# A change to a kernel

A Trainium2 kernel in Tile. Each change is traced through the code before it is run; then its result is given, and at the end why.

## The inputs

From the reference program:

~~~python
D_MODEL = 1024
BATCH = 1
SEQ = 1024
DEPTH = 1
DEC_BATCH = 8
DEC_SEQ = 1
PAST_LEN = 1024
PAGE_SIZE = 128
HEAD_DIM = 64
N_HEADS_A = D_MODEL // 128
N_KV_A = N_HEADS_A // 4
GROUP_A = N_HEADS_A // N_KV_A
CMP_BLK = 32
CMP_STRIDE = 16
SLC_BLK = 64
N_SEL = 16
WINDOW = 512
Q_BLOCK = 128
C_CONV = D_MODEL // 2
CONV_W = 31
N_MEM = 256
N_HEADS_M = 4
D_FF = ((8 * D_MODEL // 3 + 127) // 128) * 128
FFN_CONV_W = 3
ROPE_THETA = 500000.0
ROPE_DIM = HEAD_DIM // 4
EPS = 1e-6
BIG = 1e9
N_ROW_COMP = 4
Q_A_COLS = N_HEADS_A * HEAD_DIM
KV_A_COLS = 3 * 2 * N_KV_A * HEAD_DIM
GATE_A_COLS = 3 * N_HEADS_A
GLU_COLS = 2 * C_CONV
Q_M_COLS = N_HEADS_M * HEAD_DIM
MERGE_COLS = 3 * D_MODEL
IN_COLS = Q_A_COLS + KV_A_COLS + GATE_A_COLS + GLU_COLS + Q_M_COLS + MERGE_COLS
kernel_name = 'nsa_conformer_memory_hybrid_step'
~~~

The reference program's inputs, by name, type and shape:

~~~text
x_prompt: float32 [1, 1024, 1024]
x_sample: float32 [8, 1, 1024]
cache_nsa: float32 [1, 80, 128, 4, 2, 64]
cache_win: float32 [1, 8, 512, 2, 2, 64]
cache_conv: float32 [1, 8, 30, 512]
cache_ffn: float32 [1, 8, 2, 2816]
cache_mem: float32 [1, 8, 256, 2, 4, 64]
page_table: int32 [8, 8]
mem_prompt: float32 [1, 256, 1024]
norm_attn: float32 [1, 1024]
w_in: float32 [1, 1024, 5656]
q_norm: float32 [1, 64]
k_norm: float32 [1, 3, 64]
cmp_pe: float32 [1, 2, 32, 64]
w_cmp: float32 [1, 2, 32, 64, 64]
w_o_nsa: float32 [1, 512, 1024]
conv_w: float32 [1, 31, 512]
conv_b: float32 [1, 512]
conv_ln_g: float32 [1, 512]
conv_ln_b: float32 [1, 512]
w_o_conv: float32 [1, 512, 1024]
norm_mem: float32 [1, 1024]
w_mem_kv: float32 [1, 1024, 512]
mq_norm: float32 [1, 64]
mk_norm: float32 [1, 64]
w_o_mem: float32 [1, 256, 1024]
w_out: float32 [1, 1024, 1024]
norm_ffn: float32 [1, 1024]
w_ffn_up: float32 [1, 1024, 5632]
ffn_conv_w: float32 [1, 3, 2816]
ffn_conv_b: float32 [1, 2816]
w_ffn_down: float32 [1, 2816, 1024]
~~~

## The kernel

This version passes the check below. Parts that the changes do not touch are left out, as marked.

~~~python
import math
from contextlib import ExitStack
import concourse.bass as bass
import concourse.tile as tile
from concourse import mybir
F = mybir.dt.float32
R = mybir.dt.float32r
I32 = mybir.dt.int32
AF = mybir.ActivationFunctionType
OP = mybir.AluOpType
AX = mybir.AxisListType
PSUM = bass.MemoryType.PSUM
DRAM = bass.MemoryType.DRAM
T = 1032
TS = 1024
NB = 8
TW = 344
TH = 516
# ... lines 19 to 25 left out
for _n, _w in (("na", 8), ("nf", 8), ("nm", 8), ("qg", 1), ("kc", 1), ("ks", 1), ("kw", 1), ("mq", 1), ("mk", 1),
               ("cb", 4), ("lg", 4), ("lb", 4), ("fb", 22), ("cw", 4 * 31), ("fw", 22 * 3), ("pm", 1), ("vd", 1), ("hm", 1), ("hs", 1)):
    VEC[_n] = _off
# ... lines 29 to 34 left out
    pass
class Plan:
    LAT = {("PE", "ACT"): 200, ("PE", "DVE"): 290, ("ACT", "DVE"): 150, ("ACT", "PE"): 280, ("DVE", "PE"): 260,
           ("DVE", "ACT"): 180, ("POOL", "PE"): 240, ("ACT", "ACT"): 150, ("DVE", "DVE"): 125, ("POOL", "POOL"): 100,
# ... lines 39 to 45 stand in the diff
    def box(self, x):
        t, ap, off = x.tensor, x.ap, x.offset
        if bass.MemoryType.DRAM in str(x.space):
            return t.name, (0, 1, off, off + 1 + sum((n - 1) * abs(s) for s, n in ap)), None
        if t.name not in self.at:
            return t.name, (0, 128, 0, 512), None
        s0 = ap[0][0]
        start, end = self.at[t.name]
        p, f = off // s0, start + off % s0
        return "sbuf", (p, p + ap[0][1], f, f + 1 + sum((n - 1) * abs(s) for s, n in ap[1:])), (start, end, t.name)
    def touch(self, o, name, box, tile, write):
        t = tile if tile else (box[2], box[3], name)
        for part in range(t[0] // 512, (t[1] - 1) // 512 + 1):
            l = self.acc.setdefault((name, part), [])
            for b, q, w, u in l:
                if (write or w) and q is not o:
# ... lines 62 to 65 left out
                    if hit:
                        o.deps[q] = o.deps.get(q, False) or (w and not write)
# ... lines 68 to 71 left out
            l.append((box, o, write, t))
    def record(self, eng, method, f, a, k):
        o = Op()
        o.eng, o.fn, o.n, o.opt = eng, (lambda: f(*a, **k)), self.count, self.opt
        o.prio = self.count if self.prio is None else self.prio
        self.count += 1
        o.deps = {}
        outs = [a[0] if a else k["out"]]
        if "accum_out" in k:
            outs.append(k["accum_out"])
        if method == "tensor_tensor_reduce":
            outs.append(a[7])
        ins = [x for x in list(a[1:7]) + [v for n, v in k.items() if n not in ("out", "accum_out")] if self.is_ap(x)]
        if "in_offset" in k:
            ins.append(k["in_offset"].ap)
        for x in ins:
            self.touch(o, *self.box(x), False)
        for x in outs:
            self.touch(o, *self.box(x), True)
        if eng == "PE":
            self.touch(o, "group " + a[0].tensor.name, (0, 1, 0, 1), None, k.get("start", True))
# ... lines 93 to 102 stand in the diff
    @staticmethod
    def cost(eng, method, a, k, outs, ins):
        def size(x):
            return math.prod(x.shape[1:])
        n = max([size(x) for x in outs + ins if Plan.is_ap(x) and bass.MemoryType.DRAM not in str(x.space)] or [0])
        psum = any(bass.MemoryType.PSUM in str(x.space) for x in ins)
# ... lines 109 to 115 stand in the diff
            return max(107.0, c), min(0.0, c - 107.0)
        if eng == "ACT":
            return 0.8333 * n + (50.0 if psum else 92.0) + 95.0 * aps + (93.0 if "accum_out" in k else 0.0), 0
        if eng == "POOL":
# ... lines 120 to 172 stand in the diff
    def __getattr__(self, method):
        f = getattr(self._e, method)
        if not self._p.on:
            return f
        return lambda *a, **k: self._p.record(self._n, method, f, a, k)
class Arena:
    def __init__(self, nc, words, table):
        self.nc, self.table, self.live, self.count, self.at, self.twin = nc, table, {}, 0, {}, {}
        self.base = -(-nc.sbuf_base // 32) * 32
        nc.alloc_sbuf_tensor("slab", [128, words], F)
    def tensor(self, name, shape, dtype, word):
        self.count += 1
        x = self.nc.alloc_sbuf_tensor_at(f"{name}_{self.count}", list(shape), dtype, offset=self.base + 4 * word).ap()
        self.at[x.tensor.name] = (word, word + math.prod(shape[1:]))
        return x
    def plain(self, x):
        if x.tensor.name not in self.twin:
            self.twin[x.tensor.name] = self.tensor("plain", x.shape, F, self.at[x.tensor.name][0])
        return self.twin[x.tensor.name]
class Scope:
    def __init__(self, arena, name):
        self.arena, self.name, self.tiles, self.turn = arena, name, {}, {}
        self.at, self.end = arena.table[name]
        self.start = self.at
        for n, x in arena.live.items():
            assert self.end <= x.start or x.end <= self.start, (name, n)
        arena.live[name] = self
    def tile(self, shape, dtype, name, bufs=1):
        l = self.tiles.setdefault(name, [])
        i = self.turn.get(name, -1) + 1
        self.turn[name] = i
        if i < bufs:
            n = math.prod(shape[1:])
            s = self.at
            self.at += -(-n // 8) * 8
            assert self.at <= self.end, (self.name, self.at - self.start)
            x = self.arena.tensor(name, shape, dtype, s)
            l.append(x)
        return l[i % min(bufs, len(l))]
    def close(self):
        del self.arena.live[self.name]
class Banks:
# ... lines 215 to 217 left out
    def use(self, **names):
        self.names = {k: [self.all[i] for i in v] for k, v in names.items()}
    def __call__(self, name):
        i = self.turn.get(name, -1) + 1
# ... lines 222 to 233 left out
E0, LL = ('a', 'vp'), 'pp'
# ... lines 235 to 244 left out
WORDS = 53200
# ... lines 246 to 248 left out
LAY = {"cp": (0, 1496), "rp": (1496, 6616), "rw": (6616, 8152), "fs": (6616, 8152), "xb": (28792, 37048), "xt": (8152, 24664),
       "x4": (24664, 28792), "wp": (24664, 28792), "x2": (37048, 45304), "us": (45304, 47904), "wx": (47904, 52512),
       "v1": (52512, 53200), "fa": (37048, 42216), "g0a": (8152, 16408), "g0b": (28792, 37048), "g1a": (16408, 28792),
       "g1b": (50464, 52528), "ga": (43240, 45304), "acc": (37048, 43240), "acc0": (45824, 47904), "ra": (45304, 45824),
       "rb": (52528, 53200), "hpool": (8152, 25784), "yp": (8152, 24664),
       **{n: (25784 + a, 25784 + a + b) for n, (a, b) in _REL.items()}}
B4 = {'S': (4, 5, 6), 'PT': (2, 3, 1), 'PV': (7,), 'pj': (0,)}
# ... lines 256 to 262 stand in the diff
    dp = top.enter_context(tc.tile_pool(name="dp", bufs=1, space=DRAM))
    plan = Plan()
    arena = Arena(nc, WORDS, LAY)
    plan.at = arena.at
    bank = Banks(top.enter_context(tc.tile_pool(name="psum", bufs=1, space=PSUM)))
    bank.use(pj=(0, 1), tr=(2, 3), S=(4, 5), nn=(6,), sm=(7,))
    cp, rp, rw = [Scope(arena, n) for n in ("cp", "rp", "rw")]
    act, vec, pool, pe, sp = [Engine(plan, n, e) for n, e in (("ACT", nc.scalar), ("DVE", nc.vector), ("POOL", nc.gpsimd),
# ... lines 271 to 273 left out
    plan.on = True
    def table(name):
        plan.table("ACT", lambda: tc.keep_in_program_order(nc.scalar.preload_act_table_set(name)))
    def hi(e, out, in_, scale=None):
        if e == "a":
            act.activation(out, in_, AF.Copy, scale=1.0 if scale is None else scale)
        elif e == "p":
            pool.tensor_scalar(out, in_, 1.0 if scale is None else scale, 0.0, op0=OP.mult, op1=OP.add)
        elif scale is None:
            vec.tensor_copy(out, in_)
        else:
# ... lines 285 to 290 stand in the diff
    ident = cp.tile([128, 128], F, name="ident")
    vt = cp.tile([128, NVEC], F, name="vt")
    ones_f = cp.tile([128, 128], F, name="ones_f")
    bd_f = cp.tile([128, 128], F, name="bd_f")
# ... lines 295 to 302 left out
    def V(n, i=0):
        return vt[:, VEC[n] + i:VEC[n] + i + 1]
    specs = []
    def add_chunk(ap, n):
        ids = []
        for k0 in range(0, n, 4):
            m = min(4, n - k0)
            ids.append((len(specs), k0, m))
            specs.append((ap[:, k0:k0 + m], m))
        return ids
    LEAD = 3
    ws = {"dma": 0, "split": 0, "engines": E0, "lead": LEAD}
    wt_tiles, w_tiles = {}, {}
    def w_dma(i):
        ap, n = specs[i]
        t = rw.tile([128, 4, 128], F, name="wt", bufs=3)
        keep = plan.prio
        if plan.opt:
            plan.prio = ws.get("prio", 5e5)
        sp.dma_start(t[:, :n], ap)
        plan.prio = keep
        wt_tiles[i] = t
    def w_split(i):
        keep = plan.prio
        if plan.opt:
            plan.prio = ws.get("prio", 5e5)
# ... lines 329 to 336 left out
        plan.prio = keep
    def w_get(i):
# ... lines 339 to 344 left out
        while ws["dma"] < min(ws["split"] + 3, len(specs)):
            w_dma(ws["dma"])
            ws["dma"] += 1
        assert ws["split"] - i <= 5
        return w_tiles[i]
    def mm3(ps, wh, wl, xh, xl, start, stop, **k):
        pe.matmul(ps, wh, xh, start=start, stop=False, **k)
        pe.matmul(ps, wh, xl, start=False, stop=False, **k)
        pe.matmul(ps, wl, xh, start=False, stop=stop, **k)
    def unit(ids, ps, X, ks):
        c, nth = 0.0, 0
        for (i, k0, n) in ids:
# ... lines 357 to 360 left out
            for k in mine:
                xh, xl = X(k)
                mm3(ps, wh[:, k - k0], wl[:, k - k0], xh, xl, k == ks[0], k == ks[-1])
                c += 3 * (ps.shape[-1] / 2.4 + 3)
# ... lines 365 to 370 left out
    def rstd(ss, c, y0, ty, n):
        p = ss.shape[0]
        act.activation(y0, ss, AF.Ln, scale=c, bias=EPS)
        act.activation(y0, y0, AF.Exp, scale=-0.5)
        vec.scalar_tensor_tensor(ty, ss, EPS / c, y0, OP.add, OP.mult)
        vec.scalar_tensor_tensor(ty, ty, -0.5 * c, y0, OP.mult, OP.mult)
        vec.scalar_tensor_tensor(ty, ty, 1.5, y0, OP.add, OP.mult)
    hpool, ap_, xp_ = Scope(arena, "hpool"), Scope(arena, "ap"), Scope(arena, "x0")
    H = [(hpool.tile([128, 8, TW], R, name=f"hh{t}"), hpool.tile([128, 8, TW], R, name=f"hl{t}")) for t in range(3)]
    smp = hpool.tile([128, 10, NB], F, name="smp")
    qD = dp.tile([4, 128, T], F, name="qD")
# ... lines 382 to 393 stand in the diff
    order = ["a0", "a1", "mem0", "mem1", "mem2", "mem3", "a2", "b0", "b1", "b2", "a3", "b3", "qm0", "qm1", "q0", "q1", "q2", "q3", "kv2", "kv4", "kv0", "kv1", "kv3", "kv5"] + ["gm%d" % m for m in range(24)]
    def src(n):
        s = n.rstrip("0123456789")
        m = int(n[len(s):])
# ... lines 398 to 410 left out
    def load_n(t):
        x = xp_.tile([128, 3, 1024], F, name="xn", bufs=2)
        for i, (o, n) in enumerate(tiles[:3 if t < 3 else 2]):
# ... lines 414 to 423 left out
    def head_norm1(z, n, dim=128):
# ... lines 425 to 428 left out
        hi("p", sh[:dim, :n], sq[:dim, :n])
        lo("p", sl[:dim, :n], sq[:dim, :n], sh[:dim, :n])
        return sh, sl
    def head_norm2(z, n, shl, gain, out, dim=128):
# ... lines 433 to 436 left out
        ty = ap_.tile([128, TW], F, name="ty", bufs=2)
# ... lines 438 to 464 left out
    omT = bp.tile([128, 2, T], F, name="omT")
# ... lines 466 to 488 left out
    G = gp.tile([128, 4, 30 + T], F, name="G")
    CV = [gp.tile([128, T], F, name="CV")] + [G[:, c, 30:30 + T] for c in range(3)]
# ... lines 491 to 494 left out
    def conv(c):
        plan.opt, plan.prio = True, 8e5 + c
        acc = CV[c][:, 0:TS]
# ... lines 498 to 506 left out
        plan.opt, plan.prio = False, None
# ... lines 508 to 582 left out
    def flush():
        while later:
            later.pop(0)()
    def project(names, touter=False):
        seq = [(n, t) for t in range(3) for n in names] if touter else [(n, t) for n in names for t in range(3)]
# ... lines 588 to 618 left out
        ps = bank("pj")
# ... lines 620 to 634 left out
    def mem_attention():
# ... lines 636 to 658 left out
        def scores(h, ip):
            S = bank("S")
# ... lines 661 to 693 left out
        seq = [(h, ip) for h in range(4) for ip in range(4)]
        scores(*seq[0])
        yield 450.0
        for n, (h, ip) in enumerate(seq):
# ... lines 698 to 701 left out
            if n + 1 < len(seq):
                scores(*seq[n + 1])
                yield 450.0
            yield from values(h, ip)
    def conv_norm():
        sp.dma_start(d.o_convs, cst)
        for t in range(3):
            ss = bank("nn")
            for c in range(4):
                z = CV[c][:, tok(t)]
                sh = ap_.tile([128, TW], R, name="sqh", bufs=3)
                sl = ap_.tile([128, TW], R, name="sql", bufs=3)
                hi("a", sh, z)
                lo(LL[c % 2], sl, z, sh)
                pe.matmul(ss[:, :TW], ones, sh, start=(c == 0), stop=False)
                pe.matmul(ss[:, :TW], ones, sl, start=False, stop=(c == 3))
            for c in range(4):
                z = CV[c][:, tok(t)]
                vec.scalar_tensor_tensor(z, ss[:, :TW], -1.0 / 512, z, OP.mult, OP.add)
            ss = bank("nn")
            for c in range(4):
                sh, sl = head_norm1(CV[c][:, tok(t)], TW)
# ... lines 724 to 726 left out
            ty = ap_.tile([128, TW], F, name="ty", bufs=2)
            rstd(ss[:, :TW], 1.0 / 512, y0, ty, TW)
            for c in range(4):
                z = CV[c][:, tok(t)]
# ... lines 731 to 737 stand in the diff
        ap_.close()
    sc = {}
    KCF = VCF = None
    kcb = cp.tile([64, 4], F, name="kcb")
    idx = hpool.tile([128, NB], I32, name="idx")
    def page_index():
        p1 = bp.tile([128, NB], I32, name="pt1")
        sp.dma_start(p1, d.pt)
        vec.tensor_scalar(idx, p1, 16.0, V("pm"), op0=OP.mult, op1=OP.add)
    def gather(out, src_, b):
        pool.indirect_dma_start(out=out.rearrange("p r c -> p (r c)"), out_offset=None, in_=src_, in_offset=bass.IndirectOffsetOnAxis(ap=idx[:, b:b + 1], axis=0))
    def compress():
        kp = Scope(arena, "kc")
        wch, wcl, rtp = [], [], []
        for c in range(2):
# ... lines 753 to 756 left out
            hi("p", h, w)
            lo("p", l, w, h)
            wch.append(h)
            wcl.append(l)
            rf = kp.tile([128, TS], F, name="rf", bufs=1)
            sp.dma_start(rf, kvD[4 + c, :, 0:TS])
            rtp.append((kp.tile([128, 8, 256], R, name=f"rth{c}"), kp.tile([128, 8, 256], R, name=f"rtl{c}")))
            for par in range(2):
                for g in range(2):
                    i_ = rf[g * 64:(g + 1) * 64].rearrange("p (n l r) -> p n l r", l=8, r=2)[:, :, :, par]
                    hh, ll = (rtp[c][x][par * 64:(par + 1) * 64, :, g * 64:(g + 1) * 64].rearrange("p l n -> p n l") for x in range(2))
                    hi("a", hh, i_)
                    z = kp.tile([128, 64, 8], F, name="rfz", bufs=1)
                    act.activation(z[par * 64:(par + 1) * 64], i_, AF.Copy)
                    lo("v", ll, z[par * 64:(par + 1) * 64], hh)
            pq = kp.tile([128, 8, 2], F, name="pq", bufs=2)
            sp.dma_start(pq, d.pe[c])
            hi("p", rtp[c][0][:, :, 128:130], pq)
            lo("p", rtp[c][1][:, :, 128:130], pq, rtp[c][0][:, :, 128:130])
        raw = {}
        def load(b):
            r = kp.tile([128, 8, 256], F, name="raw", bufs=2)
# ... lines 779 to 827 left out
    def decode_prep():
# ... lines 829 to 881 left out
        for i in range(4):
# ... lines 883 to 885 left out
            s1 = kp.tile([64, 288], R, name="ks1", bufs=2)
# ... lines 887 to 893 left out
            ty = kp.tile([64, 288], F, name="kty", bufs=2)
# ... lines 895 to 901 left out
        vec.tensor_tensor(KCF, KCF, sw, op=OP.add)
# ... lines 903 to 928 left out
        S = bank("S")
# ... lines 930 to 978 left out
    def decode():
# ... lines 980 to 987 left out
        raw = {}
# ... lines 989 to 1014 left out
        S = [bank("S"), bank("S"),
             bank("nn")]
        Sm = bank("sm")
        for b in range(NB):
            rs, rw, rm = raw.pop((0, b))
            for n, src_ in enumerate((rs[:, 0:4], rs[:, 4:8], rw, rm.rearrange("p c n -> p (c n)"))):
                kh = kp.tile([128, 512], R, name="kth", bufs=TB)
                kl = kp.tile([128, 512], R, name="ktl", bufs=TB)
                if n < 2:
# ... lines 1024 to 1026 left out
                    src_ = tr
# ... lines 1028 to 1062 left out
        P = kp.tile([128, 12, NB, 16], R, name="dP")
# ... lines 1064 to 1086 left out
        for b in range(NB):
            rs, rw, rm = raw.pop((1, b))
            vS = kp.tile([128, 12, 2, 128], R, name="vS", bufs=VB)
            vM = kp.tile([128, 2, 2, 256], R, name="vM", bufs=VB)
            for i_, o in ((rs, vS[:, 0:8]), (rw.rearrange("p (t c) -> p t c", c=128), vS[:, 8:12]), (rm, vM)):
                hi(VH, o[:, :, 0], i_)
                lo(VL, o[:, :, 1], i_, o[:, :, 0])
            load_next()
            pv = bank("S")
            for t in range(12):
                pe.matmul(pv[0:16, 0:256], P[:, t, b], vS[:, t].rearrange("p x e -> p (x e)"), start=(t == 0), stop=False)
# ... lines 1098 to 1105 left out
            act.activation(zs, pv[0:16, 0:256].rearrange("p (x e) -> p x e", x=2), AF.Copy)
            act.activation(zm, pm[0:8].rearrange("p (x c e) -> p x c e", x=2, c=2), AF.Copy)
# ... lines 1108 to 1113 left out
        os_ = oS.rearrange("p b h -> p (b h)")
        vec.tensor_tensor(os_, os_, oB[:, 0:64], op=OP.add)
        i_ = oB[:, 64:128].rearrange("p (b c h) -> p b c h", c=2, h=4)
# ... lines 1117 to 1123 stand in the diff
        page_index()
        plan.opt, plan.prio = True, 9e5
        for b in range(NB):
            sp.dma_start(d.o_wins[b, 0:511], d.cw[b, 1:512])
        for m in range(GM1):
            gates(m)
        plan.opt, plan.prio = False, None
# ... lines 1131 to 1134 left out
        kcp = sc["kcp"] = Scope(arena, "kcp")
# ... lines 1136 to 1140 left out
    ws["engines"] = ("a", "v")
# ... lines 1142 to 1145 left out
    bp.close()
    oD = dp.tile([4, 128, T], F, name="oD")
    q4 = Scope(arena, "q4")
# ... lines 1149 to 1156 left out
    bank.use(**B4)
# ... lines 1158 to 1200 left out
    def unit4(g, i, hp, br):
# ... lines 1202 to 1205 left out
        P = q4.tile([128, 2, 1024 if br == "s" else 704], F, name="P" + br, bufs=2)
        st = q4.tile([128, 24], F, name="st", bufs=6)
        h = 4 * g + 2 * hp
        late = plan.prio
        plan.prio = late - AH
        for hh in range(2):
            q = qs[:, hh, i * 128:(i + 1) * 128]
            pieces = [(0, n)] if n <= 512 else [(0, n - 512), (n - 512, 512)]
            for x, (c, m) in enumerate(pieces):
                S = bank("S")
# ... lines 1216 to 1226 left out
        if br == "w":
            S = bank("S")
# ... lines 1229 to 1236 left out
        ns = 2 if br == "s" else 4
# ... lines 1238 to 1247 left out
        plan.prio = late
# ... lines 1249 to 1254 left out
        for x, grp in enumerate(groups):
# ... lines 1256 to 1274 left out
            for y, kt in enumerate(grp):
                v = VCP[:, g] if kt == "c" else VN[g, bi][:, k0 // 128 + kt]
                first = br == "w" and x == 0 and y == 0
# ... lines 1278 to 1289 left out
    plan.opt, plan.prio = True, 9e5
    ws["engines"] = W4
    ws["prio"] = FP
    for m in range(GM1, 24):
        gates(m)
    plan.opt, plan.prio = False, None
# ... lines 1296 to 1299 left out
    for c in range(4):
# ... lines 1301 to 1303 left out
        sp.dma_start(oD[c, :, TS:T], oz[:, c])
# ... lines 1305 to 1308 left out
    p0 = plan.count + 1000.0
    for n, (g, i, hp, br) in enumerate(keys4):
        if (i, br) == (ORD[3], "w"):
            plan.prio = p0 + n + BP
            if hp == 0:
                build_q(g, 1)
            elif g == 0:
                build_q(1, 0)
        if (g, i, hp, br) == (1, ORD[0], 0, "w"):
            plan.prio = p0 + n - 6.0
            build_k(1, 1)
            build_k(1, 0)
        plan.prio = p0 + n
        unit4(g, i, hp, br)
    plan.prio = None
    q4.close()
    e1, ep = Scope(arena, "e1"), Scope(arena, "ep")
    table("sigmoid_and_others")
# ... lines 1327 to 1334 stand in the diff
            for t in range(3):
                sg = ep.tile([128, TW], F, name="sg5", bufs=2)
                act.activation(sg, f[:, tok(t)], AF.Sigmoid)
                vec.tensor_tensor(f[:, tok(t)], f[:, tok(t)], sg, op=OP.mult)
        hi("a", X[0], f)
        lo("v", X[1], f, X[0])
    ep.close()
    ws["engines"] = ("p", "v")
    ws.pop("prio")
    hpool.close()
    bank.use(pj=(0, 1, 2, 3, 4, 5), ss=(6, 7))
    yp, gp5 = Scope(arena, "yp"), Scope(arena, "gp5")
# ... lines 1347 to 1349 left out
    branches = ((1, oC, 0, range(0, 4)), (2, oM, 4, range(4, 6)), (0, oN, 6, range(6, 10)))
# ... lines 1351 to 1357 left out
    for n, (m, (br, X, k0, ks)) in enumerate(seq5):
        if n + 1 < len(seq5):
            gate_load(seq5[n + 1][0], seq5[n + 1][1][0])
        g = gq.pop((m, br))
        act.activation(g, g, AF.Sigmoid)
        for t in range(3):
            ps = pj()
            drain(unit(wo_ids[m], ps[:, :TW], lambda k: (X[0][:, k - k0, tok(t)], X[1][:, k - k0, tok(t)]), ks))
# ... lines 1366 to 1369 left out
            else:
# ... lines 1371 to 1374 left out
                if br == 0:
                    hi("a", Y[0][:, m, tok(t)], yf)
                    lo("v", Y[1][:, m, tok(t)], yf, Y[0][:, m, tok(t)])
    gp5.close()
    e1.close()
    xs, wp, xb, us, wx, v1 = [Scope(arena, n) for n in ("x2", "wp", "xb", "us", "wx", "v1")]
    X2 = [xs.tile([128, 8, TH], F, name=f"x2{h}") for h in range(2)]
    for h in range(2):
        for q in range(2):
            sp.dma_start(X2[h][:, 4 * q:4 * q + 4], d.xT[h, :, 4 * q:4 * q + 4])
    table("natural_log_exp_and_others")
# ... lines 1386 to 1403 stand in the diff
        del defer[:]
        for f in old:
            f()
    norm0 = []
    for h in range(2):
        ss = [bank("ss") for x in range(2)]
        for m in range(8):
            for x in range(2):
                ps = pj()
                cols = slice(h * TH + x * TP_, h * TH + (x + 1) * TP_)
                drain(unit(wout_ids[h][m], ps[:, :TP_], lambda k: (Y[0][:, k, cols], Y[1][:, k, cols]), range(8)))
                run_defer()
                z = X2[h][:, m, pieces[x]]
                vec.tensor_tensor(z, z, ps[:, :TP_], op=OP.add)
                sq = wp.tile([128, TP_], F, name="sq_", bufs=3)
                sh = wp.tile([128, TP_], R, name="sqh_", bufs=3)
                sl = wp.tile([128, TP_], R, name="sql_", bufs=3)
                act.activation(sq, z, AF.Square)
                hi("p", sh, sq)
                lo("v", sl, sq, sh)
                def sums(m=m, ss=ss[x], sh=sh, sl=sl):
# ... lines 1425 to 1431 stand in the diff
        if h == 0:
# ... lines 1433 to 1458 stand in the diff
        if u[0] == "d":
            c0, nc_ = dgroups[u[1]]
            t = rawt[n % 2][:, :nc_ * 256].rearrange("p (c m) -> p c m", m=256)
            sp.dma_start(t, d.wdn[u[2]][:, c0:c0 + nc_])
# ... lines 1463 to 1466 left out
        for i in range(2):
            t = rawt[(2 * n + i) % 4].rearrange("p (c m) -> p c m", m=128)
            sp.dma_start(t, d.wup[(22 if u[0] == "v" else 0) + 2 * u[1] + i])
# ... lines 1470 to 1489 stand in the diff
            add(r[0, 1], r[0, 1], r[0, 0], OP.subtract)
        src_ = {"1": r[0, 0], "2": r[0, 1], "6": r[0, 0], "5": s1, "3": r[0, 1], "7": r[1, 0], "4": r[1, 1]}[p]
        if units[n][0] == "d":
            i = wst["slot"]
            wst["slot"] += 1
            i, q = i // 2, i % 2 * 2
        else:
            i, q = wst["slot"] // 2, 0
            wst["slot"] += 2
# ... lines 1499 to 1506 stand in the diff
        while wst["prep"] < min(j + lead + 1, len(seq)):
            w_prep(wst["prep"])
            wst["prep"] += 1
        wh, wl = w_tiles.pop(("s", j))
        k = wh.shape[1]
        if p == "1":
            bk[n] = {b: [bank(b) for _ in range(2)] for b in "ABC"}
        ps = bk[n][{"1": "A", "6": "A", "7": "A", "4": "A", "5": "B", "3": "B", "2": "C"}[p]]
# ... lines 1515 to 1521 left out
    bank.use(A=(0, 1, 2, 3), B=(4, 5), C=(6, 7))
    fs = Scope(arena, "fs")
    FS = fs.tile([128, 22, NB, 3], F, name="FS")
# ... lines 1525 to 1531 stand in the diff
        a = fa.tile([128, T], F, name="ua", bufs=4)
        w = [V("fw", c * 3 + k) for k in range(3)]
        vec.tensor_scalar(a[:, 0:TS], u[:, 2:2 + TS], w[2], V("fb", c), op0=OP.mult, op1=OP.add)
        vec.scalar_tensor_tensor(a[:, 0:TS], u[:, 1:1 + TS], w[1], a[:, 0:TS], OP.mult, OP.add)
        vec.scalar_tensor_tensor(a[:, 0:TS], u[:, 0:TS], w[0], a[:, 0:TS], OP.mult, OP.add)
        vec.tensor_copy(FS[:, c, :, 2], u[:, 2 + TS:2 + T])
        vec.tensor_copy(UO[:, c], u[:, TS:TS + 2])
        s3 = fs.tile([128, NB, 3], F, name="s3", bufs=2)
        wv = vt[:, VEC["fw"] + c * 3:VEC["fw"] + c * 3 + 3]
        vec.tensor_tensor(s3, FS[:, c], wv[:, None, :].to_broadcast([128, NB, 3]), op=OP.mult)
        vec.tensor_reduce(a[:, TS:T], s3, AX.X, OP.add)
        vec.tensor_scalar(a[:, TS:T], a[:, TS:T], V("fb", c), None, op0=OP.add)
        act.activation(a, a, AF.Gelu_apprx_tanh)
        gA[c] = a
    def up_product(j):
        n, p = seq[j]
        kind, pr = units[n]
        for x, ps in product(j, XB, UPL):
            def out(i, h):
# ... lines 1551 to 1618 stand in the diff
        s_.close()
    wx.close()
    S_ = {n: Scope(arena, n) for n in ("g0a", "g0b", "g1a", "g1b", "fs", "acc", "acc0", "ra", "rb")}
    rB = S_["g0b"].tile([128, 2, T], F, name="rB")
    tmp = S_["fs"].tile([128, 2, TH], F, name="tmp")
# ... lines 1624 to 1632 stand in the diff
        z = {(i, h): (rA, rB)[i][:, :k, h * TH:(h + 1) * TH] for i in range(2) for h in range(2)}
# ... lines 1634 to 1658 stand in the diff
    for g in range(len(dgroups)):
        if g + 1 < len(dgroups):
            g_load(g + 1, 0)
            g_load(g + 1, 1)
        for p in range(4):
            if p == 1 and g + 1 < len(dgroups):
                g_prep(g + 1)
            for _ in range(7):
                P = seq[j][1]
# ... lines 1668 to 1676 stand in the diff
                j += 1
            if g == RG:
                for m in range(2 * p, 2 * p + 2):
# ... lines 1680 to 1687 stand in the diff
                        y = slice(h * TH, (h + 1) * TH)
# ... lines 1689 to 1695 stand in the diff
    "o_mem": (4, 128, 256),
}
def _constants():
# ... lines 1699 to 1702 left out
    def rope(pos):
        ang = pos.astype(f)[None, :] * inv[:, None]
        C = np.ones((64, len(pos)), f)
        S = np.zeros((64, len(pos)), f)
# ... lines 1707 to 1710 left out
    C, S = rope(np.concatenate([np.arange(1024), np.full(8, 1024)]))
    c["ropeC"], c["ropeS"] = np.concatenate([C, C]), np.concatenate([S, S])
    end = np.arange(64) * 16 + 31
    C, S = rope(end)
# ... lines 1715 to 1722 left out
    c["mc"] = np.where((end[None, None, :] <= q) & (np.arange(64) < 63)[None, None, :], f(0), big)
# ... lines 1724 to 1818 left out
    for n, shape in _OUTS.items():
        setattr(d, n, nc.dram_tensor(n, shape, F, kind="ExternalOutput").ap())
# ... lines 1821 to 1829 left out
~~~

## The check

Each version is built for the chip and then run in the instruction-level simulator with its race detector on. The run must end, and the outputs must be finite and agree with the reference within bounds. A version can fail by a data race, a semaphore race, a deadlock, NaN or inf, wrong values, a read of memory that it has not written, or a refusal by the build. The simulator fills memory that was never written with NaN and refuses most reads of bytes that still belong to an earlier tile. Tile gives a tile its slot at its first write; tiles of one tag take their slots in the order in which the code first writes them, while other ready work may be reordered; a deadlock over slots is found when the kernel is built.

## Change 1, to the kernel above

~~~diff
--- before.py
+++ after.py
@@ -39,7 +39,7 @@
            ("PE", "PE"): 0}
     def __init__(self):
         self.on, self.opt, self.prio, self.count = False, False, None, 0
-        self.acc, self.new, self.wait, self.free, self.floor, self.done = {}, [], {}, {}, 0.0, []
+        self.acc, self.new, self.wait, self.free, self.done = {}, [], {}, {}, []
     @staticmethod
     def is_ap(x):
         return hasattr(x, "tensor") and hasattr(x, "ap")
@@ -93,10 +93,17 @@
         if method == "activation" and a[2] not in (AF.Copy, AF.Square):
             self.touch(o, "table", (0, 1, 0, 1), None, False)
         o.ns, o.lat = self.cost(eng, method, a, k, outs, ins)
+        o.alts = None
         self.new.append(o)
+        return o, outs, ins
+    def record_any(self, forms):
+        o, outs, ins = self.record(*forms[0])
+        o.alts = {}
+        for eng, method, f, a, k in forms:
+            o.alts[eng] = ((lambda f=f, a=a, k=k: f(*a, **k)),) + self.cost(eng, method, a, k, outs, ins)
     def table(self, eng, fn):
         o = Op()
-        o.eng, o.fn, o.n, o.opt, o.prio, o.deps, o.ns, o.lat = eng, fn, self.count, False, self.count, {}, 1300.0, 0
+        o.eng, o.fn, o.n, o.opt, o.prio, o.deps, o.ns, o.lat, o.alts = eng, fn, self.count, False, self.count, {}, 1300.0, 0, None
         self.count += 1
         self.touch(o, "table", (0, 1, 0, 1), None, True)
         self.new.append(o)
@@ -109,7 +116,7 @@
         aps = sum(1 for x in ins if size(x) == 1 and n > 1)
         if "dma" in method:
             x = outs[0]
-            return (1040.0, 3000) if eng == "POOL" else (60.0 + math.prod(x.shape) * 4 / 180.0, 2000)
+            return (1040.0, 3000) if eng == "POOL" else (max(500.0, math.prod(x.shape) / 89.0), 2000)
         if eng == "PE":
             c = size(outs[0]) * (2 if method == "transpose" else 1 if a[1].dtype == R else 4)
             c = c / 2.4 + 3.0
@@ -120,53 +127,58 @@
             return (2.1 * n + 150.0 if method == "tensor_tensor" else 0.8333 * n + 161.0 + 83.0 * aps), 0
         two = method in ("tensor_copy", "tensor_scalar", "memset") and not psum
         return (0.52 if two else 1.0417) * n + 69.0 + 61.0 * aps, 0
-    def flush(self, rest=False):
-        done, users, left = self.wait, {}, 0
-        cand = {}
+    def flush(self):
+        users, heaps, n = {}, {}, 0
         for o in self.new:
-            o.left, o.ready = 0, 0.0 if o.opt else self.floor
-            for q, raw in o.deps.items():
-                if q.__dict__.get("end") is None:
-                    users.setdefault(q, []).append((o, raw))
-                    q.__dict__.setdefault("users", []).append((o, raw))
-                    o.left += 1
-                else:
-                    o.ready = max(o.ready, self.after(q, o, raw))
+            o.left = len(o.deps)
+            for q in o.deps:
+                users.setdefault(q, []).append(o)
             if not o.left:
-                self.wait.setdefault(o.eng, []).append(o)
-        self.pending = getattr(self, "pending", 0) + sum(1 for o in self.new if not o.opt)
-        self.rest = getattr(self, "rest", 0) + sum(1 for o in self.new if o.opt)
-        self.new = []
-        while self.pending or (rest and self.rest):
+                self.enter(o)
+        n = len(self.new)
+        while n:
             best = None
             for e, l in self.wait.items():
+                f = self.free.get(e, 0.0)
+                l = [o for o in l if o.alts is None or self.first(e, o)]
                 if not l:
                     continue
-                f = self.free.get(e, 0.0)
-                t = max(f, min(o.ready for o in l))
-                o = min((o for o in l if o.ready <= t + SLK[e]), key=lambda o: (o.prio, o.n))
-                t = max(f, o.ready)
+                t = max(f, min(o.ready[e] for o in l))
+                o = min((o for o in l if o.ready[e] <= t + SLK[e]), key=lambda o: (o.prio, o.n))
+                t = max(f, o.ready[e])
                 if best is None or t < best[0]:
-                    best = (t, o)
-            t, o = best
-            self.wait[o.eng].remove(o)
+                    best = (t, o, e)
+            t, o, e = best
+            for x in (o.alts or (e,)):
+                self.wait[x].remove(o)
+            if o.alts:
+                o.eng, (o.fn, o.ns, o.lat) = e, o.alts[e]
             self.done.append(o)
-            o.end = self.free[o.eng] = t + o.ns
+            o.end = self.free[e] = t + o.ns
             o.fn()
-            if o.opt:
-                self.rest -= 1
-            else:
-                self.pending -= 1
-                self.floor = max(self.floor, o.end + 300.0)
-            for u, raw in o.__dict__.pop("users", ()):
-                u.ready = max(u.ready, self.after(o, u, raw))
+            n -= 1
+            for u in users.pop(o, ()):
                 u.left -= 1
                 if not u.left:
-                    self.wait.setdefault(u.eng, []).append(u)
-    def after(self, q, o, raw):
-        if q.eng == o.eng and not raw:
+                    self.enter(u)
+    def enter(self, o):
+        o.ready = {e: max([self.after(q, e, raw) for q, raw in o.deps.items()] or [0.0]) for e in (o.alts or (o.eng,))}
+        for e in o.ready:
+            self.wait.setdefault(e, []).append(o)
+    def first(self, e, o):
+        end = max(self.free.get(e, 0.0), o.ready[e]) + o.alts[e][1]
+        for x in o.alts:
+            if x != e:
+                t = max(self.free.get(x, 0.0), o.ready[x])
+                t += sum(q.alts[x][1] if q.alts else q.ns for q in self.wait[x]
+                         if q is not o and (q.prio, q.n) < (o.prio, o.n) and q.ready[x] <= t)
+                if t + o.alts[x][1] < end:
+                    return False
+        return True
+    def after(self, q, e, raw):
+        if q.eng == e and not raw:
             return q.end
-        return q.end + q.lat + self.LAT.get((q.eng, o.eng), 200)
+        return q.end + q.lat + self.LAT.get((q.eng, e), 200)
 class Engine:
     def __init__(self, plan, name, eng):
         self._p, self._n, self._e = plan, name, eng
@@ -256,7 +268,7 @@
 FP, GSB, OTB, CVP = 0.0, 3, 4, 8e5
 AH, BP = 2.5, 4.0
 SLK = {'PE': 30.0, 'ACT': 60.0, 'DVE': 60.0, 'POOL': 60.0, 'SP': 60.0}
-NH, NL, NA, UH, UL, US, VM7, GH, GL, GS, UPL, DNL, RG = "a", "vp", "v", "a", "vvp", "vp", "ppp", "a", "vp", "v", 3, 7, 2
+HE, LE, UPL, DNL, RG = "ap", "vp", 3, 8, 2
 ORD = (7, 6, 5, 4, 3, 2, 1, 0)
 RB, RW, TB, VB, KH = 3, 3, 2, 2, 'p'
 def _body(tc, nc, d, top):
@@ -285,6 +297,20 @@
             vec.tensor_scalar(out, in_, scale, None, op0=OP.mult)
     def lo(e, out, in_, h):
         (vec if e == "v" else pool).tensor_tensor(out, in_, h.bitcast(F), op=OP.subtract)
+    def either(*forms):
+        plan.record_any([(e._n, m, getattr(e._e, m), a, k) for e, m, a, k in forms])
+    def hi_(out, in_, engines="ap"):
+        f = {"a": (act, "activation", (out, in_, AF.Copy), dict(scale=1.0)),
+             "p": (pool, "tensor_scalar", (out, in_, 1.0, 0.0), dict(op0=OP.mult, op1=OP.add)),
+             "v": (vec, "tensor_copy", (out, in_), {})}
+        either(*[f[e] for e in engines])
+    def two_(out, x, y, op, engines="vp"):
+        either(*[({"v": vec, "p": pool}[e], "tensor_tensor", (out, x, y), dict(op=op)) for e in engines])
+    def lo_(out, in_, h, engines="vp"):
+        two_(out, in_, h.bitcast(F), OP.subtract, engines)
+    def split_(h, l, x):
+        hi_(h, x, HE)
+        lo_(l, x, h, LE)
     def halves2(z, x, f):
         act.activation(z, f, AF.Copy, scale=V("hs"))
         vec.scalar_tensor_tensor(x, f, V("hm"), z.bitcast(F), OP.mult, OP.add)
@@ -382,12 +408,12 @@
     kvD = dp.tile([6, 128, T], F, name="kvD")
     qmD = dp.tile([2, 128, T], F, name="qmD")
     kmD = dp.tile([2, 128, 256], F, name="kmD")
-    cnD = dp.tile([128, 4, T], F, name="cnD")
-    omD = dp.tile([128, 2, T], F, name="omD")
+    cnD = dp.tile([4, 128, T], F, name="cnD")
+    omD = dp.tile([2, 128, T], F, name="omD")
     gaD = dp.tile([24, T], F, name="gaD")
     gmD = dp.tile([24, 128, T], F, name="gmD")
-    xD = dp.tile([128, 8, T], F, name="xD")
-    gD = dp.tile([128, 22, T], F, name="gD")
+    xD = dp.tile([2, 8, 128, TH], F, name="xD")
+    gD = dp.tile([22, 128, T], F, name="gD")
     chunks = {}
     for m in range(4):
         chunks["a%d" % m] = None
@@ -731,7 +757,7 @@
                 vec.scalar_tensor_tensor(z, z, V("lg", c), ty, OP.mult, OP.mult)
                 vec.tensor_scalar(z, z, V("lb", c), None, op0=OP.add)
         for c in range(4):
-            sp.dma_start(cnD[:, c], CV[c])
+            sp.dma_start(cnD[c], CV[c])
         mp.close()
         vm.close()
         gp.close()
@@ -1117,7 +1143,7 @@
         for c in range(2):
             for par in range(2):
                 vec.tensor_copy(omT[par * 64:(par + 1) * 64, c, TS:T], i_[par * 64:(par + 1) * 64, :, c, 2 * c + par])
-        sp.dma_start(omD, omT)
+        sp.dma_start(omD.rearrange("c p t -> p c t"), omT)
         kp.close()
         sc["dq"].close()
     def side():
@@ -1327,8 +1353,8 @@
     oC = [e1.tile([128, 4, T], R, name=f"oC{x}") for x in range(2)]
     oM = [e1.tile([128, 2, T], R, name=f"oM{x}") for x in range(2)]
     oN = [e1.tile([128, 4, T], R, name=f"oN{x}") for x in range(2)]
-    for x, (X, src_) in enumerate([((oC[0][:, c], oC[1][:, c]), cnD[:, c]) for c in range(4)] +
-                                   [((oM[0][:, c], oM[1][:, c]), omD[:, c]) for c in range(2)] + [((oN[0][:, c], oN[1][:, c]), oD[c]) for c in range(4)]):
+    for x, (X, src_) in enumerate([((oC[0][:, c], oC[1][:, c]), cnD[c]) for c in range(4)] +
+                                   [((oM[0][:, c], oM[1][:, c]), omD[c]) for c in range(2)] + [((oN[0][:, c], oN[1][:, c]), oD[c]) for c in range(4)]):
         f = ep.tile([128, T], F, name="ld5", bufs=3)
         sp.dma_start(f, src_)
         if x < 4:
@@ -1386,18 +1412,17 @@
     pieces = [slice(x * TP_, (x + 1) * TP_) for x in range(2)]
     XB = {n: [xb.tile([128, 4, TH], R, name=f"B{n}{x}") for x in "hl"] for n in "12"}
     defer = []
-    def split(X, z, n, k):
-        hi(NH[k % len(NH)], X[0][n], z)
-        lo(NL[k % len(NL)], X[1][n], z, X[0][n])
+    def split(X, z, n):
+        split_(X[0][n], X[1][n], z)
     def ffn_rstd(ss):
         y0 = wp.tile([128, TH], F, name="y0_")
         ty = wp.tile([128, TH], F, name="ty_")
         for x in range(2):
             rstd(ss[x][:, :TP_], 1.0 / 1024, y0[:, pieces[x]], ty[:, pieces[x]], TP_)
         return ty
-    def ffn_z(h, k, ty, e="v"):
+    def ffn_z(h, k, ty):
         z = X2[h][:, k]
-        (vec if e == "v" else pool).scalar_tensor_tensor(z, z, V("nf", k), ty, OP.mult, OP.mult)
+        vec.scalar_tensor_tensor(z, z, V("nf", k), ty, OP.mult, OP.mult)
         return z
     def run_defer():
         old = list(defer)
@@ -1425,7 +1450,11 @@
                     pe.matmul(ss[:, :TP_], ones, sh, start=(m == 0), stop=False)
                     pe.matmul(ss[:, :TP_], ones, sl, start=False, stop=(m == 7))
                 defer.append(sums)
-            sp.dma_start(xD[:, m, h * TH:(h + 1) * TH], X2[h][:, m])
+            sp.dma_start(xD[h, m], X2[h][:, m])
+            if h:
+                act.activation(X2[1][:, m], X2[1][:, m], AF.Copy, scale=V("nf", m))
+                if m > 3:
+                    two_(X2[1][:, m - 4], X2[1][:, m], X2[1][:, m - 4], OP.subtract)
             if norm0:
                 norm0.pop(0)()
         run_defer()
@@ -1433,26 +1462,26 @@
             ty0 = ffn_rstd(ss)
             for k in range(8):
                 def one(k=k):
-                    split(XB["12"[k // 4]], ffn_z(0, k, ty0), (slice(None), k % 4), k)
+                    split(XB["12"[k // 4]], ffn_z(0, k, ty0), (slice(None), k % 4))
                 norm0.append(one)
     yp.close()
     rw.close()
     xt = Scope(arena, "xt")
-    for n in "6537":
+    for n in "6753":
         XB[n] = [xt.tile([128, 4, TH], R, name=f"B{n}{x}") for x in "hl"]
-    t2_ = us.tile([128, TH], F, name="t2")
+    t2_ = arena.tensor("t2", [128, 4, TH], F, arena.at[XB["3"][1].tensor.name][0])
     uS = [us.tile([128, 2 + T], F, name=f"uS{i}") for i in range(2)]
     ty1 = ffn_rstd(ss)
-    wst = {"raw": 0, "prep": 0, "slot": 0, "n": 0}
+    wst = {"raw": 0, "prep": 0, "slot": 0}
     raws, slot = {}, {}
-    s1t = wx.tile([128, 512], F, name="s1")
+    s1t = [wx.tile([128, 512], F, name="s1"), us.tile([128, 512], F, name="s1")]
     rawt = [wx.tile([128, 1024], F, name=f"raw{i}") for i in range(4)]
     NU = 22
     units = [("u", p) if v == 0 else ("v", p) for p in range(11) for v in range(2)]
     dgroups = [(0, 4), (4, 4), (8, 4), (12, 4), (16, 4), (20, 2)]
     units += [("d", j, p) for j in range(len(dgroups)) for p in range(4)]
-    PR = "1265374"
-    seq = [(0, "1"), (0, "2"), (1, "1"), (1, "2")] + [(0, p) for p in PR[2:]] + [(1, p) for p in PR[2:]]
+    PR = "1267453"
+    seq = [(n, p) for n in range(2) for p in "12"] + [(0, "6"), (1, "6")] + [(n, p) for n in range(2) for p in PR[3:]]
     seq += [(n, p) for n in range(2, len(units)) for p in PR]
     def raw_load(n):
         u = units[n]
@@ -1470,20 +1499,19 @@
             for j in range(2):
                 raws[n][i, j] = t[:, 4 * j:4 * j + 4]
     def add(out, x, y, op):
-        e = US[wst["n"] % len(US)]
-        wst["n"] += 1
-        (vec if e == "v" else pool).tensor_tensor(out, x, y, op=op)
+        two_(out, x, y, op)
     def w_prep(j):
         n, p = seq[j]
         if n not in raws:
             raw_load(n)
         r = raws[n]
         k = r[0, 0].shape[1]
-        s1 = s1t[:, :k * 128].rearrange("p (c m) -> p c m", m=128)
+        s1 = (s1t[n % 2] if n < NU else s1t[0][:, n % 2 * 256:])[:, :k * 128].rearrange("p (c m) -> p c m", m=128)
         if p == "6":
             add(s1, r[1, 0], r[1, 1], OP.add)
             add(r[1, 0], r[0, 0], r[1, 0], OP.subtract)
             add(r[0, 0], s1, r[0, 0], OP.subtract)
+        elif p == "7":
             if n + 1 < len(units) and n + 1 not in raws:
                 raw_load(n + 1)
         elif p == "3":
@@ -1499,8 +1527,7 @@
         if i not in slot:
             slot[i] = [rp.tile([128, 4, 128], R, name=nm, bufs=5) for nm in ("wh", "wl")]
         h, l = [x[:, q:q + k] for x in slot[i]]
-        hi(UH[j % len(UH)], h, src_)
-        lo(UL[j % len(UL)], l, src_, h)
+        split_(h, l, src_)
         w_tiles["s", j] = (h, l)
     def product(j, B, lead):
         n, p = seq[j]
@@ -1525,7 +1552,7 @@
     UO = fs.tile([128, 22, 2], F, name="UO")
     sp.dma_start(FS, d.cffn)
     v11 = v1.tile([128, TH], F, name="v11")
-    vS = {(0, 0): v11}
+    vS = {(0, 0): v11, (0, 1): fs.tile([128, TH], F, name="v12")}
     gA = {}
     def take_u(c, i):
         u = uS[i]
@@ -1551,68 +1578,73 @@
                 if kind == "u":
                     return uS[i][:, 2 + h * TH + x * TP_:2 + h * TH + (x + 1) * TP_]
                 return vS[i, h][:, pieces[x]]
-            if p in "165":
-                act.activation(out(*{"1": (0, 0), "6": (0, 1), "5": (1, 1)}[p]), ps, AF.Copy)
-            elif p in "237":
-                o = out(*{"2": (0, 0), "3": (0, 1), "7": (1, 1)}[p])
+            if p in "167":
+                act.activation(out(*{"1": (0, 0), "6": (0, 1), "7": (1, 1)}[p]), ps, AF.Copy)
+            elif p in "235":
+                o = out(*{"2": (0, 0), "3": (0, 1), "5": (1, 1)}[p])
                 vec.tensor_tensor(o, o, ps, op=OP.add)
             elif kind == "u":
                 act.activation(out(1, 0), ps, AF.Copy)
             else:
                 a = gA[2 * pr + 1][:, pieces[x]]
                 vec.tensor_tensor(a, a, ps, op=OP.mult)
-        if kind == "u" and p in "34":
-            take_u(2 * pr + (p == "4"), int(p == "4"))
+        if kind == "u" and p in "35":
+            take_u(2 * pr + (p == "5"), int(p == "5"))
         if kind == "v":
-            for q, i, h in (("3", 0, 0), ("3", 0, 1), ("7", 1, 1)):
+            for q, i, h in (("3", 0, 0), ("3", 0, 1), ("5", 1, 1)):
                 if p == q:
                     a = gA[2 * pr + i][:, h * TH:(h + 1) * TH]
-                    (vec if VM7[i + h] == "v" else pool).tensor_tensor(a, a, vS[i, h], op=OP.mult)
-            if p in "34":
-                c = 2 * pr + (p == "4")
-                sp.dma_start(gD[:, c], gA[c])
+                    two_(a, a, vS[i, h], OP.mult)
+            if p in "35":
+                c = 2 * pr + (p == "5")
+                sp.dma_start(gD[c], gA[c])
     for i in range(2):
         vec.memset(uS[i][:, 0:2], 0.0)
-    def norm1():
-        A_ = (slice(None),)
+    Z0, Z1 = X2
+    A_ = (slice(None),)
+    def sub(o, x, y):
+        two_(o, x, y, OP.subtract)
+    def norm1(p):
         for k in range(4):
-            z, zz = ffn_z(1, k, ty1), ffn_z(1, k + 4, ty1)
-            nadd(X2[0][:, k], z, X2[0][:, k], k)
-            nadd(t2_, zz, X2[0][:, k], k + 1)
-            split(XB["6"], t2_, A_ + (k,), k)
-            nadd(X2[0][:, k + 4], X2[0][:, k + 4], t2_, k)
-        wp.close()
-        x4 = Scope(arena, "x4")
-        XB["4"] = [x4.tile([128, 4, TH], R, name=f"B4{x}") for x in "hl"]
-        for k in range(4):
-            split(XB["5"], X2[0][:, k], A_ + (k,), k)
-        for k in range(4):
-            split(XB["3"], X2[1][:, k + 4], A_ + (k,), k)
-        for k in range(4):
-            nadd(X2[1][:, k], X2[1][:, k + 4], X2[1][:, k], k)
-            split(XB["7"], X2[1][:, k], A_ + (k,), k)
-        for k in range(4):
-            split(XB["4"], X2[0][:, k + 4], A_ + (k,), k)
-        xs.close()
-        return x4
-    def nadd(o, x, y, k):
-        (vec if NA[k % len(NA)] == "v" else pool).tensor_tensor(o, x, y, op=OP.subtract)
-    x4 = norm1()
+            t2, a, b = t2_[:, k], Z1[:, k], Z1[:, k + 4]
+            if p == 0:
+                two_(a, a, ty1, OP.mult)
+                two_(t2, a, Z0[:, k], OP.add)
+                split(XB["6"], t2, A_ + (k,))
+            elif p == 1:
+                split(XB["7"], a, A_ + (k,))
+                two_(b, b, ty1, OP.mult)
+            elif p == 2:
+                sub(Z0[:, k + 4], Z0[:, k + 4], t2)
+                split(XB["4"], Z0[:, k + 4], A_ + (k,))
+            elif p == 3:
+                sub(Z0[:, k], b, t2)
+                split(XB["5"], Z0[:, k], A_ + (k,))
+            else:
+                split(XB["3"], b, A_ + (k,))
+    norm1(0)
+    wp.close()
+    x4 = Scope(arena, "x4")
+    XB["4"] = [x4.tile([128, 4, TH], R, name=f"B4{x}") for x in "hl"]
+    late = {(1, "1"): 1, (0, "6"): 2, (1, "6"): 3, (0, "7"): 4}
     table("gelu_apprx_tanh_and_others")
-    fa = Scope(arena, "fa")
-    vS[0, 1] = fa.tile([128, TH], F, name="v12")
-    vS[1, 1] = fa.tile([128, TH], F, name="v22")
-    ga = Scope(arena, "ga")
-    rA = ga.tile([128, 2, T], F, name="rA")
     def g_load(g, part):
         c0, n = dgroups[g]
         k = n // 2
-        sp.dma_start((rB if part else rA)[:, :k], gD[:, c0 + part * k:c0 + (part + 1) * k])
+        sp.dma_start((rB if part else rA)[:, :k], gD[c0 + part * k:c0 + (part + 1) * k].rearrange("c p t -> p c t"))
     nup = 7 * NU
     for j in range(nup):
         if j == nup - 14:
+            ga = Scope(arena, "ga")
+            rA = ga.tile([128, 2, T], F, name="rA")
             g_load(0, 0)
         up_product(j)
+        if seq[j] in late:
+            norm1(late[seq[j]])
+        if seq[j] == (0, "7"):
+            xs.close()
+            fa = Scope(arena, "fa")
+            vS[1, 1] = fa.tile([128, TH], F, name="v22")
     sp.dma_start(d.o_ffnp, UO)
     sp.dma_start(d.o_ffns, FS)
     for s_ in (xb, xt, x4, us, v1, fa, fs):
@@ -1624,9 +1656,9 @@
     acc = [S_["acc0"].tile([128, T], F, name=f"acc{m}") for m in range(2)] + [S_["acc"].tile([128, T], F, name=f"acc{m}") for m in range(2, 8)]
     xr = [S_[n].tile([128, TH], F, name="xr") for n in ("ra", "rb")]
     GB = [{}, {}]
-    for p, sc_ in zip("1256374", ("g0b", "g0b", "g0b", "g0a", "g0a", "g0a", "g0a")):
+    for p, sc_ in zip("1267453", ("g0b", "g0b", "g0b", "g0a", "g0a", "g0a", "g0a")):
         GB[0][p] = [S_[sc_].tile([128, 2, TH], R, name=f"G{p}{x}") for x in "hl"]
-    for p, sc_ in zip("1265374", ("g1a",) * 6 + ("g1b",)):
+    for p, sc_ in zip("1267453", ("g1a",) * 6 + ("g1b",)):
         GB[1][p] = [S_[sc_].tile([128, 2, TH], R, name=f"G{p}{x}") for x in "hl"]
     def g_prep(g):
         k = dgroups[g][1] // 2
@@ -1634,25 +1666,20 @@
         n_ = (slice(None), slice(0, k))
         t_ = tmp[:, :k]
         X = GB[g % 2]
-        c = [0]
         def sp_(p, f):
-            c[0] += 1
-            hi(GH[c[0] % len(GH)], X[p][0][n_], f)
-            lo(GL[c[0] % len(GL)], X[p][1][n_], f, X[p][0][n_])
-        def ad_(o, x, y):
-            c[0] += 1
-            (vec if GS[c[0] % len(GS)] == "v" else pool).tensor_tensor(o, x, y, op=OP.subtract)
+            split_(X[p][0][n_], X[p][1][n_], f)
+        ad_ = two_
         sp_("1", z[0, 0])
         sp_("2", z[1, 0])
-        ad_(z[0, 0], z[0, 1], z[0, 0])
-        ad_(t_, z[1, 1], z[0, 0])
+        ad_(z[0, 1], z[1, 1], z[0, 1], OP.subtract)
+        ad_(t_, z[0, 1], z[0, 0], OP.add)
         sp_("6", t_)
-        ad_(z[1, 0], z[1, 0], t_)
+        sp_("7", z[0, 1])
+        ad_(z[1, 0], z[1, 0], t_, OP.subtract)
+        sp_("4", z[1, 0])
+        ad_(z[0, 0], z[1, 1], t_, OP.subtract)
         sp_("5", z[0, 0])
         sp_("3", z[1, 1])
-        ad_(z[0, 1], z[1, 1], z[0, 1])
-        sp_("7", z[0, 1])
-        sp_("4", z[1, 0])
     g_load(0, 1)
     g_prep(0)
     j = nup
@@ -1668,9 +1695,9 @@
                 for x, ps in product(j, {q: [v[:, :dgroups[g][1] // 2] for v in w] for q, w in GB[g % 2].items()}, DNL):
                     def o(i, h):
                         return acc[2 * p + i][:, h * TH + x * TP_:h * TH + (x + 1) * TP_]
-                    t_ = {"1": ((0, 0),), "2": ((0, 0),), "6": ((0, 1),), "5": ((1, 1),), "3": ((0, 1),), "7": ((1, 1),), "4": ((1, 0),)}[P]
+                    t_ = {"1": ((0, 0),), "2": ((0, 0),), "6": ((0, 1),), "7": ((1, 1),), "4": ((1, 0),), "5": ((1, 1),), "3": ((0, 1),)}[P]
                     for i, h in t_:
-                        if g == 0 and P in "1654":
+                        if g == 0 and P in "1674":
                             act.activation(o(i, h), ps, AF.Copy)
                         else:
                             vec.tensor_tensor(o(i, h), o(i, h), ps, op=OP.add)
@@ -1680,8 +1707,8 @@
                     for h in range(2):
                         y = slice(h * TH, (h + 1) * TH)
                         x_ = xr[h]
-                        sp.dma_start(x_, xD[:, m, y])
-                        pool.tensor_tensor(acc[m][:, y], acc[m][:, y], x_, op=OP.add)
+                        sp.dma_start(x_, xD[h, m])
+                        two_(acc[m][:, y], acc[m][:, y], x_, OP.add)
             if g == len(dgroups) - 1:
                 for m in range(2 * p, 2 * p + 2):
                     for h in range(2):
@@ -1689,7 +1716,7 @@
                         sp.dma_start(d.o_y[:, m, y], acc[m][:, y])
     plan.on = False
     with tc.manual_schedule(engines=MANUAL):
-        plan.flush(True)
+        plan.flush()
 _OUTS = {
     "o_y": (128, 8, T), "o_rows": (4, 128, T), "o_win": (2, 128, T), "o_wins": (8, 512, 256),
     "o_convp": (128, 4, 30), "o_convs": (128, 4, 8, 31), "o_ffnp": (128, 22, 2), "o_ffns": (128, 22, 8, 3),
~~~

### Trace

**Step 1. Hunks in order.**
- `Plan`: `floor` goes, `alts` and `record_any` arrive, DMA cost changes, `flush` is rewritten with `enter` and `first`.
- Constants: engine-choice strings become `HE, LE`; `DNL` goes 7 to 8.
- Helpers `either`, `hi_`, `two_`, `lo_`, `split_`.
- DRAM tiles `cnD, omD, xD, gD` get new layouts, with their stores and loads.
- `X2[1]` is scaled and differenced inside the `h` loop.
- `xt` order becomes "6753"; `t2_` aliases `XB["3"][1]`; `s1t` becomes two buffers; `PR` becomes "1267453".
- `w_prep` moves the next raw load from "6" to "7".
- `v12` moves to `fs`; `up_product`, `norm1`, `g_prep` and the down accumulation follow the new order; `fa` and `ga` open later.

**Step 2. Scheduler: can it stop or misorder?** `o.left = len(o.deps)`, decremented through `users`, so an op is emitted only after all of its dependencies. Could `first` reject an op on every engine, leaving `best` as None? Rejection on e needs (start on x plus queue plus cost) < `end` on e, where `end` has no queue term. The engine with the smallest `end` therefore cannot be rejected. `self.wait[x].remove(o)` runs over all alternatives, and `enter` put the op in each of those lists. `o.alts[eng]` is a one-tuple plus the `cost` pair, which unpacks into `o.fn, o.ns, o.lat`. `table` sets `alts` too. `self.new` is no longer cleared, which matters only if `flush` is called twice; the printed code calls `plan.flush()` once. The pruning lines in `touch` are left out, so nothing is claimed about them.

**Step 3. Engine legality.** Pool may not touch PSUM, as the Trainium skill's PSUM page states. Operands of `hi_`, `lo_` and `two_` are `X2`, `XB`, `ty1`, `t2_`, raw weights, `s1t`, the `wh`/`wl` slots, `gA`, `vS`, `rA`/`rB`, `tmp`, `GB`, `acc` and `xr`, all in SBUF. Every `ps` read stays on `act.activation` or `vec.tensor_tensor`. All two-input VectorE forms start at partition 0, so the cross-quadrant hang in the skill's VectorE page has no case here. `AF.Copy` with a `V(...)` scale has the form of `halves2`.

**Step 4. DRAM layouts.** `cnD[c]` and `omD[c]` are [128, T], matching `CV[c]` and `ld5`. `omD.rearrange("c p t -> p c t")` is [128, 2, T], matching `omT`. `xD[h, m]` is [128, TH] at the store and at the `xr` load. `gD[c]` is [128, T]; the `g_load` slice rearranges to [128, k, T], matching `rA[:, :k]`. `box` sums all dims for DRAM, so stores and loads overlap as they should.

**Step 5. Right-operand algebra.** In the `h == 1` loop the order is Square, residual store, scaling by `nf`, and for m > 3 `Z1[m-4] = Z1[m] - Z1[m-4]`. At m=4 that gives B22-B12 for k=0; m=7 gives k=3. Does the store or the square see scaled data? Both are recorded first, so the in-place write waits on them. `norm0` has eight entries and m pops eight, so `Z0` is normalised.

`norm1(0)`: a = T3, t2 = T3 + B11 = T2, split to "6". `norm1(1)`: "7" = T3, b = B22 normalised. `norm1(2)`: B21 - T2 to "4". `norm1(3)`: B22 - T2 = B12 - B11 to "5". `norm1(4)`: B22 to "3". Each matches its weight factor: S2 with T2, S3 with T3, A22 with T4, S1 with T1, S4 with B22.

**Step 6. When are those operands ready?** `seq` begins (0,1),(0,2),(1,1),(1,2),(0,6),(1,6),(0,7),(0,4),(0,5),(0,3). "7" is written after (1,1), first read at (0,7). "4" is written after (0,6), read at (0,4). "5" is written after (1,6), read at (0,5). "3" is written after (0,7), read at (0,3). All writes precede the reads.

**Step 7. Is `ty1` read after its memory is given away?** `wp.close()` follows `norm1(0)`, and `x4` covers the same words 24664 to 28792, yet `norm1(1)` runs `two_(b, b, ty1, OP.mult)`. Closing emits no instruction. The first write to `XB["4"]` is in `norm1(2)`, recorded later, and `touch` compares word ranges. The write that covers `ty1`'s words waits for the `ty1` read, so the bytes are intact.

**Step 8. `t2_` over `XB["3"][1]`.** Both are [128, 4, TH] at one word. `norm1(3)` reads `t2_` last; `norm1(4)` then writes the alias through `split`. No product reads "3" before that.

**Step 9. Space, in words.** `xt`: 4·4128 = 16512, exactly its range. `us`: 1040·2 + 512 = 2592 of 2600. `wx`: 512 + 4096 = 4608, exact. `fs`: 528 + 48 + 520 + 2·24 = 1144 of 1536. `fa`: 4128 + 520 = 4648 of 5168. `g0b`: 2064 + 3·2064 = 8256, exact; `g0a` 8256, `g1a` 12384, `g1b` 2064, all exact. `fa` opens after `xs.close()`; `ga` at `nup - 14`, so no live scope overlaps.

**Step 10. Weights.** Prep "6" forms s1, then r10 = A11-A21, then r00 = S2; "7" takes r10, "4" r11, "5" s1, "3" r01 - r00. Units 0 and 1 interleave, but `s1t[n % 2]` separates them. `raw_load(2)` comes at (1,"7") and overwrites raw tiles 0 and 1, which unit 0 finished at (0,"3"). For a middle n the tiles overwritten are those of n-1, finished. At n=22 the d load fills `rawt[0]`, last used by unit 20. A d unit uses k·128 = 256 columns of `s1t[0]` at offset 0 or 256, within 512.

**Step 11. `DNL` 8.** Nine half-slots can be live of ten; prep j+8 reuses the half-slot of j-2. At j = nup, the eighth d prep ahead takes the full slot of product nup-1, already recorded. It holds.

**Step 12. Accumulation order.** Bank A carries 1, 6, 7, 4; B carries 5, then 3; the left-out start flags keep their relative order. Output (0,1) = U2 copied at 6, plus P5+P3 at 3. Output (1,1) = U3 copied at 7, plus P5 at 5. Output (1,0) = U3+P4 at 4. Row 1 is thus complete at "5" and row 0 at "3", which agrees with `take_u` and the `gD` stores. `gA[1]` is set at (0,5), before (1,4). `vS[1,1]` exists from (0,7), before (1,7).

The down path copies on "1674" for g == 0: each of the four outputs is first written by a copy, and 2, 5, 3 add afterwards.

**Step 13. `g_prep`.** z01 = T3, t = T2, z10 = T4, z00 = B22 - T2 = T1, z11 = B22. "1" and "2" are split before z00 and z10 change.

**Step 14. Weighing.** No fault was followed to a failure. The riskiest new access is the late `ty1` read under `x4`; it is closed by `late = {(1, "1"): 1, (0, "6"): 2, ...}` together with range-based `touch`. What remains uncertain is left-out code in `touch` and any unseen use of a removed name. The forecast is a pass.

Verdict before the run: it passes the check (chance of passing: 86 in 100).

### Result

The version passed the check.

## Why change 1 passed

A near version read memory that it had not written, or went out of bounds:

~~~text
RuntimeError: Attempt to read data for sbuf tensor ty__267_345 (id: 273) accessed memory that's potentially conflicting with
  - B4l_290_368 (line 197, 
~~~

From that version to this one:

~~~diff
--- before.py
+++ after.py
@@ -1614,9 +1614,9 @@
             elif p == 1:
                 split(XB["7"], a, A_ + (k,))
+                two_(b, b, ty1, OP.mult)
             elif p == 2:
                 sub(Z0[:, k + 4], Z0[:, k + 4], t2)
                 split(XB["4"], Z0[:, k + 4], A_ + (k,))
             elif p == 3:
-                two_(b, b, ty1, OP.mult)
                 sub(Z0[:, k], b, t2)
                 split(XB["5"], Z0[:, k], A_ + (k,))
~~~

The easiest place to break is `ty1`. It lives in `wp`, and `wp.close()` follows `norm1(0)`; `x4` then takes the same words, 24664 to 28792, for `XB["4"]`. Closing a scope emits nothing, so what keeps the value is record order: in `norm1(1)`, `two_(b, b, ty1, OP.mult)` is recorded before `norm1(2)` writes `XB["4"]` through `split`. `box` turns both into word ranges, so the later write waits for the earlier read.

The near version had that multiply under `p == 3`. `late` runs stage 2 after (0, "6") and stage 3 after (1, "6"), so B4 was written first and the recorded dependency made the read wait for the overwrite. The message names exactly this pair: a read of `ty__267` against `B4l_290`.

By the printed tile sizes, with `TP_` taken as 258 (its line is left out), nine 264-word squares and `y0_` precede `ty_`. It then sits at words 2896 to 3412 of the scope, inside B4l's 2064 to 4128, which fits the message. The rule comes from the code and the message: reused words protect a value only for reads recorded before the overwrite. On a chip the near version would presumably read B4 data as `ty1` (not run).

The trace in hindsight. Step 7 decided it, and the near version's message confirms its pair.
- Step 10, "A d unit uses k·128 = 256 columns": the last group is (20, 2), so `k` is 1 there and the width is 128. The bound of 512 still holds.
- Step 3, "All two-input VectorE forms start at partition 0": true of the new helpers' operands, but `lo("v", ll, z[par * 64:...` starts at 64 for `par` 1, both inputs alike.

Recounted, the spaces in step 9, the slots in step 11 and the algebra in steps 5 and 13 hold. Steps 7 and 12 leaned on left-out lines (the overlap test in `touch`, the start flags). The pass settles those doubts for the simulator only.

To carry over. When a change splits a computation into stages and closes a scope between them, list every value still held in that scope and check that its last read is recorded before the first write of the new tile on those words.
